# A change to a kernel

A Trainium2 kernel in raw Bass. Each change is traced through the code before it is run; then its result is given, and at the end why.

## The inputs

From the reference program:

~~~python
D_MODEL = 1024
BATCH = 1
SEQ = 512
DEPTH = 2
MIX_WIDTH = D_MODEL
SSM_WIDTH = MIX_WIDTH // 2
POOL_WIDTH = MIX_WIDTH - SSM_WIDTH
SSM_GROUP = 16
SSM_GROUPS = SSM_WIDTH // SSM_GROUP
SSM_STATE = 64
POOL_WINDOWS = (2, 4, 8, 16)
POOL_GROUPS = 4
POOL_GROUP_WIDTH = POOL_WIDTH // POOL_GROUPS
PEER_HEADS = 8
PEER_N_KEYS = 128
PEER_N_EXPERTS = PEER_N_KEYS * PEER_N_KEYS
PEER_KEY_DIM = 256
PEER_HALF = PEER_KEY_DIM // 2
PEER_TOPK = 16
PEER_CHUNK = 128
RMS_EPS = 1e-6
DT_MIN = 1e-3
DT_MAX = 1e-1
kernel_name = 'hybrid_s5_pool_peer'
_drawn_inputs = setup_inputs
def setup_inputs(seed: int = 0) -> dict:
    key = jax.random.key(seed)
    ks = jax.random.split(key, 26)
    f32 = jnp.float32
    def nrm(k, shape, scale):
        return jax.random.normal(k, shape, f32) * scale
    def gain(k, shape):
        return 1.0 + 0.05 * jax.random.normal(k, shape, f32)
    nl, g, p, hh = DEPTH, SSM_GROUPS, SSM_STATE, SSM_GROUP
    x = jax.random.normal(ks[0], (BATCH, SEQ, D_MODEL), f32)
    norm_mix = gain(ks[1], (nl, D_MODEL))
    w_in = nrm(ks[2], (nl, D_MODEL, MIX_WIDTH), D_MODEL ** -0.5)
    a_re = -0.5 + 0.01 * jax.random.normal(ks[3], (nl, g, p), f32)
    a_im = math.pi * jnp.arange(p, dtype=f32) + 0.01 * jax.random.normal(ks[4], (nl, g, p), f32)
    log_dt = jax.random.uniform(ks[5], (nl, g), f32, math.log(DT_MIN), math.log(DT_MAX))
    b_re = nrm(ks[6], (nl, g, p, hh), (2 * hh) ** -0.5)
    b_im = nrm(ks[7], (nl, g, p, hh), (2 * hh) ** -0.5)
    c_re = nrm(ks[8], (nl, g, hh, p), (2 * p) ** -0.5)
    c_im = nrm(ks[9], (nl, g, hh, p), (2 * p) ** -0.5)
    d_skip = nrm(ks[10], (nl, g, hh), 1.0)
    w_glu = nrm(ks[11], (nl, SSM_WIDTH, SSM_WIDTH), SSM_WIDTH ** -0.5)
    b_glu = nrm(ks[12], (nl, SSM_WIDTH), 0.02)
    w_pool = nrm(ks[13], (nl, POOL_GROUPS, POOL_GROUP_WIDTH, POOL_GROUP_WIDTH), POOL_GROUP_WIDTH ** -0.5)
    pool_scale = gain(ks[14], (nl, POOL_WIDTH))
    g_out_ssm = gain(ks[15], (nl, SSM_WIDTH))
    g_out_pool = gain(ks[16], (nl, POOL_WIDTH))
    w_out = nrm(ks[17], (nl, MIX_WIDTH, D_MODEL), MIX_WIDTH ** -0.5)
    norm_ffn = gain(ks[18], (nl, D_MODEL))
    w_q = nrm(ks[19], (nl, D_MODEL, PEER_HEADS * PEER_KEY_DIM), D_MODEL ** -0.5)
    k1 = nrm(ks[20], (nl, PEER_N_KEYS, PEER_HALF), PEER_HALF ** -0.5)
    k2 = nrm(ks[21], (nl, PEER_N_KEYS, PEER_HALF), PEER_HALF ** -0.5)
    u_experts = nrm(ks[22], (nl, PEER_N_EXPERTS, D_MODEL), D_MODEL ** -0.5)
    v_experts = nrm(ks[23], (nl, PEER_N_EXPERTS, D_MODEL), PEER_HEADS ** -0.5)
    norm_final = gain(ks[24], (D_MODEL,))
    return {'x': x, 'norm_mix': norm_mix, 'w_in': w_in, 'a_re': a_re, 'a_im': a_im,
            'log_dt': log_dt, 'b_re': b_re, 'b_im': b_im, 'c_re': c_re, 'c_im': c_im,
            'd_skip': d_skip, 'w_glu': w_glu, 'b_glu': b_glu, 'w_pool': w_pool,
            'pool_scale': pool_scale, 'g_out_ssm': g_out_ssm, 'g_out_pool': g_out_pool,
            'w_out': w_out, 'norm_ffn': norm_ffn, 'w_q': w_q, 'k1': k1, 'k2': k2,
            'u_experts': u_experts, 'v_experts': v_experts, 'norm_final': norm_final}
def setup_inputs(seed=0):
    import zlib
    import numpy as np
    out = dict(_drawn_inputs(seed))
    spreads = {}
    factors = {'a_re': 8.0, 'b_glu': 3.921}
    for name, (base, spread) in spreads.items():
        noise = np.random.default_rng([zlib.crc32(name.encode()), seed]).standard_normal(out[name].shape)
        drawn = base * np.exp(spread * noise) if base else spread * noise
        out[name] = __import__('jax').numpy.asarray(drawn.astype(out[name].dtype))
    for name, factor in factors.items():
        out[name] = (out[name] * factor).astype(out[name].dtype)
    return out
~~~

## The kernel

This version passes the check below. Parts that the changes do not touch are left out, as marked.

~~~python
import math
from contextlib import ExitStack
import concourse.bass as bass
from concourse import mybir
F32 = mybir.dt.float32
I32 = mybir.dt.int32
U32 = mybir.dt.uint32
ALU = mybir.AluOpType
ACT = mybir.ActivationFunctionType
AX_X = mybir.AxisListType.X
P = 128
D = 1024
SEQ = 512
DEPTH = 2
TILES = SEQ // P
STEPS = DEPTH * TILES
KD = D // P
SSM = D // 2
CT = SSM // P
GROUP_CH = 16
STATE = 64
BLOCKS = (SSM // GROUP_CH) * STATE // P
BLOCK_CH = 2 * GROUP_CH
HALF = P // 2
WINDOWS = (2, 4, 8, 16)
HALO = 16
HEADS = 8
KEYS = 128
TOPK = 16
CHOICES = HEADS * TOPK
EXPERTS = KEYS * KEYS
EPS = 1e-6
PAIRS = HEADS // 2
PAIR = 2 * TOPK
SLOTS = 6
WIN_SLOTS = 3
DIAGS = 4
DOTS = 8
LOWEST = -3.0e38
ROUND = 12582912.0
TWO_PI_1 = 6.28125
TWO_PI_2 = 0.0019350051879882812
TWO_PI_3 = 2 * math.pi - TWO_PI_1 - TWO_PI_2
PI_BELOW = 3.1415925
QT, REST, CAND, LEFT, HOT, MISC = 1024, 1536, 1792, 2048, 2304, 2816
LAM_RE, LAM_IM, LOG_DT = 0, BLOCKS, 2 * BLOCKS
G_MIX = 3 * BLOCKS
D_SKIP = G_MIX + KD
B_GLU = D_SKIP + CT
P_SCALE = B_GLU + CT
G_SSM = P_SCALE + CT
G_POOL = G_SSM + CT
PARAMS = G_POOL + CT
BC = BLOCKS * GROUP_CH
def slot_plan():
    short = (-CHOICES % SLOTS) // 2
    while (CHOICES - short * (SLOTS - 2)) % SLOTS:
        short += 1
    full = (CHOICES - short * (SLOTS - 2)) // SLOTS
    rounds = [SLOTS] * (full - full // 4) + [SLOTS - 2] * short + [SLOTS] * (full // 4)
    slot_of = [j for n in rounds for j in range(n)]
    last = {j: j - SLOTS for j in range(SLOTS)}
    taken, takes, turn, turns = 0, [], [], {j: 0 for j in range(SLOTS)}
    for k, j in enumerate(slot_of):
        need = last[j] + 1 + SLOTS
        takes.append(max(0, need - taken))
        taken = max(taken, need)
        last[j] = k
        turn.append(turns[j])
        turns[j] += 1
    takes.append(CHOICES - taken)
    return slot_of, turn, turns, takes
SLOT_OF, TURN, TURNS, FREED = slot_plan()
def build(nc, x, win, wout, wglu, wpool, wq, keys, params, bc, gffn, gfinal, uv, x_state, out):
    ctx = ExitStack()
    with ctx:
        def sb(name, shape, dt=F32):
            return ctx.enter_context(nc.sbuf_tensor(name, shape, dt))
        def sem(name):
            return ctx.enter_context(nc.semaphore(name))
        wq_sb = sb("wq_sb", [P, KD, 2 * HEADS * KEYS])
        wout_sb = sb("wout_sb", [P, KD, D])
        wglu_sb = sb("wglu_sb", [P, CT, SSM])
        wpool_sb = sb("wpool_sb", [P, CT, P])
        keys_sb = sb("keys_sb", [P, 2, KEYS])
        par = sb("par", [P, PARAMS])
        gffn_sb = sb("gffn_sb", [P, D])
        slots = [sb(f"slot{j}", [P, 2 * D]) for j in range(SLOTS)]
        h_dot = sb("h_dot", [P, D])
        rows_of = sb("rows_of", [P, CHOICES], I32)
        gates = sb("gates", [P, CHOICES])
        dots = sb("dots", [P, DOTS])
        gelu_sb = sb("gelu_sb", [P, DOTS])
        diag = sb("diag", [P, DIAGS, P])
        x_pend = sb("x_pend", [P, D])
        x_front = sb("x_front", [P, D])
        h_next = sb("h_next", [P, D])
        hT = sb("hT", [P, KD, P])
        uT = sb("uT", [P, CT, P])
        poolT = sb("poolT", [P, CT, HALO + P])
# ... lines 101 to 113 left out
        hsum = sb("hsum", [P, 2])
        ident = sb("ident", [P, P])
        ones = sb("ones", [P, 1])
        mhalf = sb("mhalf", [P, TILES - 1])
        iota16 = sb("iota16", [P, TOPK])
        invcnt = sb("invcnt", [P, CT, HALO])
        acc = ctx.enter_context(nc.psum_tensor("acc", [P, D], F32))
        bank = ctx.enter_context(nc.psum_tensor("bank", [P, 4, 512], F32))
        ff = ctx.enter_context(nc.psum_tensor("ff", [P, 2, 512], F32))
        win_sb = [work[:, i * D:(i + 1) * D].rearrange("p (k n) -> p k n", k=KD) for i in range(WIN_SLOTS)]
        def piece(a, *shape):
            n = math.prod(shape)
            v = work[:, a:a + n]
            if len(shape) == 2:
                return v.rearrange("p (a b) -> p a b", a=shape[0])
            if len(shape) == 3:
                return v.rearrange("p (a b c) -> p a b c", a=shape[0], b=shape[1])
            return v
        final_in = sem("final_in")
        par_in = sem("par_in")
        bc_in = sem("bc_in")
        weights_in = sem("weights_in")
        wout_in = sem("wout_in")
        wq_in = sem("wq_in")
        x_in = sem("x_in")
        win_in = [sem(f"win_in{i}") for i in range(WIN_SLOTS)]
        row_in = [sem(f"row_in{j}") for j in range(SLOTS)]
        x_stored = sem("x_stored")
        out_stored = sem("out_stored")
        dve_own = sem("dve_own")
        act_own = sem("act_own")
        pool_own = sem("pool_own")
        consts_pe = sem("consts_pe")
        consts_act = sem("consts_act")
        consts_dve = sem("consts_dve")
        slot_free_pool = sem("slot_free_pool")
        idx_pool = sem("idx_pool")
        dot_act = sem("dot_act")
        gates_act = sem("gates_act")
        diag_pe = sem("diag_pe")
        diag_free_act = sem("diag_free_act")
        acc_dve = sem("acc_dve")
        mix_done_sp = sem("mix_done_sp")
        final_sp = sem("final_sp")
        acc_free_pe = sem("acc_free_pe")
        out_sp = sem("out_sp")
        sq_dve = sem("sq_dve")
        ms_pool = sem("ms_pool")
        rstd_dve = sem("rstd_dve")
        xn_pe = sem("xn_pe")
        hTp_dve = sem("hTp_dve")
        hT_pe = sem("hT_pe")
        win_used_sp = sem("win_used_sp")
        projA_act = sem("projA_act")
        projB_act = sem("projB_act")
        halo_act = sem("halo_act")
        uT_pe = sem("uT_pe")
        uT_dve = sem("uT_dve")
        poolT_dve = sem("poolT_dve")
        poolT_pe = sem("poolT_pe")
        bu_dve = sem("bu_dve")
        bu_free_pe = sem("bu_free_pe")
        s_pe = sem("s_pe")
        s_used_dve = sem("s_used_dve")
# ... lines 178 to 208 left out
        def _(sp):
            def load_win(m, layer):
                sp.dma_start(win_sb[m % WIN_SLOTS], win[layer, m]).then_inc(win_in[m % WIN_SLOTS], 16)
            def loads(f, layer, first, begin=False):
                if not begin:
                    sp.wait_ge(mix_done_sp, 1)
                    sp.sem_inc(mix_done_sp, -1)
                load_win(0, layer)
                if not begin:
                    sp.wait_ge(xfront_free_sp, 1)
                    sp.sem_inc(xfront_free_sp, -1)
                src = x_state if layer else x
                row = (f - layer * TILES) * P
                sp.dma_start(x_front[:, :], src[bass.ds(row, P), :]).then_inc(x_in, 16)
                if not begin:
                    sp.wait_ge(front_done_sp, 1)
                    sp.sem_inc(front_done_sp, -1)
# ... lines 226 to 242 left out
            def store(s, layer):
                sp.wait_ge(out_sp, 1)
                sp.sem_inc(out_sp, -1)
                row = (s - layer * TILES) * P
                sp.dma_start(x_state[bass.ds(row, P), :], x_pend[:, :]).then_inc(x_stored, 16)
                sp.wait_ge(x_stored, (s + 1) * 16)
                sp.sem_inc(xpend_free_dve, 1)
# ... lines 250 to 264 left out
            sp.sem_inc(front_done_sp, -1)
            sp.dma_start(final[0], gfinal).then_inc(final_in, 16)
            for t in range(TILES - 1):
                sp.dma_start(final[1 + t], x_state[t * P:(t + 1) * P, :]).then_inc(final_in, 16)
            sp.wait_ge(final_sp, 1)
            sp.sem_inc(final_sp, -1)
            for t in range(TILES - 1):
                sp.dma_start(out[t * P:(t + 1) * P, :], final[1 + t]).then_inc(out_stored, 16)
            sp.wait_ge(out_sp, 1)
            sp.sem_inc(out_sp, -1)
            sp.dma_start(out[(TILES - 1) * P:TILES * P, :], x_pend[:, :]).then_inc(out_stored, 16)
            sp.wait_ge(out_stored, 16 * TILES)
        @block.gpsimd
        def _(pool):
            def power(a, n):
                pool.wait_ge(ms_pool, 1)
                pool.sem_inc(ms_pool, -1)
                nc.gpsimd.tensor_tensor(stat[:, a + n:a + 2 * n], stat[:, a:a + n], mhalf[:, 0:n],
                                        ALU.pow).then_inc(rstd_dve, 1)
            def choices(a, b):
                for k in range(a, b):
                    if k % PAIR == 0:
                        pool.wait_ge(idx_pool, 1)
                        pool.sem_inc(idx_pool, -1)
                    if FREED[k]:
                        pool.wait_ge(slot_free_pool, FREED[k])
                        pool.sem_inc(slot_free_pool, -FREED[k])
                    nc.gpsimd.indirect_dma_start(
                        out=slots[SLOT_OF[k]][:, :], out_offset=None, in_=uv[:, :],
                        in_offset=bass.IndirectOffsetOnAxis(ap=rows_of[:, k:k + 1], axis=0),
                    ).then_inc(row_in[SLOT_OF[k]], 16)
            def step(more):
                if more:
                    choices(0, 14)
                    power(0, 1)
                    choices(14, 95)
                    power(4, 2)
                    choices(95, 103)
                    power(8, 1)
                    choices(103, CHOICES)
                else:
                    choices(0, 64)
                    power(12, TILES - 1)
                    choices(64, CHOICES)
            nc.gpsimd.memset(ident[:, :], 0.0).then_inc(pool_own, 1)
            pool.wait_ge(pool_own, 1)
            pool.sem_inc(pool_own, -1)
            nc.gpsimd.affine_select(out=ident[:, :], in_=ident[:, :], compare_op=ALU.not_equal, fill=1.0,
                                    base=0, pattern=[[-1, P]], channel_multiplier=1)
            nc.gpsimd.memset(ones[:, :], 1.0)
            nc.gpsimd.memset(mhalf[:, :], -0.5)
            nc.gpsimd.iota(iota16[:, :], pattern=[[1, TOPK]], base=0, channel_multiplier=0,
                           allow_small_or_imprecise_dtypes=True).then_inc(pool_own, 1)
            pool.wait_ge(pool_own, 1)
            pool.sem_inc(pool_own, -1)
            pool.sem_inc(consts_pe, 1)
            pool.sem_inc(consts_act, 1)
            pool.sem_inc(consts_dve, 1)
            pool.sem_inc(slot_free_pool, SLOTS)
            power(0, 1)
            power(4, 2)
            power(8, 1)
            for layer in range(DEPTH):
                s0 = layer * TILES
                with pool.Fori(s0, s0 + TILES - 1):
                    step(True)
                if layer + 1 < DEPTH:
                    step(True)
            step(False)
            power(18, 1)
        @block.scalar
        def _(act):
            def choices(a, b):
                for k in range(a, b):
                    d = k % DOTS
                    if k % PAIR == 0:
                        act.wait_ge(gates_act, 1)
                        act.sem_inc(gates_act, -1)
                    act.wait_ge(dot_act, 1)
                    act.sem_inc(dot_act, -1)
                    nc.scalar.activation(gelu_sb[:, d:d + 1], dots[:, d:d + 1], ACT.Gelu).then_inc(act_own, 1)
                    act.wait_ge(act_own, 1)
                    act.sem_inc(act_own, -1)
                    nc.scalar.activation(dots[:, d:d + 1], gelu_sb[:, d:d + 1], ACT.Copy, scale=gates[:, k:k + 1]).then_inc(act_own, 1)
                    act.wait_ge(act_own, 1)
                    act.sem_inc(act_own, -1)
                    act.wait_ge(diag_free_act, 1)
                    act.sem_inc(diag_free_act, -1)
                    nc.scalar.activation(diag[:, k % DIAGS, :], ident[:, :], ACT.Copy, scale=dots[:, d:d + 1]).then_inc(diag_pe, 1)
            def setup(layer):
                act.wait_ge(par_in, 16 * (layer + 1))
                nc.scalar.activation(small[:, 0, :], par[:, LOG_DT:LOG_DT + BLOCKS], ACT.Exp).then_inc(set_dve, 1)
                act.wait_ge(set_act, 1)
                act.sem_inc(set_act, -1)
                nc.scalar.activation(small[:, 3, :], small[:, 1, :], ACT.Exp).then_inc(act_own, 1)
                act.wait_ge(act_own, 1)
                act.sem_inc(act_own, -1)
                nc.scalar.activation(small[:, 4, :], small[:, 2, :], ACT.Sin, scale=0.5)
                nc.scalar.activation(small[:, 5, :], small[:, 2, :], ACT.Sin).then_inc(set_dve, 1)
            def square_x(f):
                act.wait_ge(x_in, 16 * (f + 1))
                nc.scalar.activation(h_next[:, :], x_front[:, :], ACT.Square, accum_out=stat[:, 2:3]).then_inc(sq_dve, 1)
            def ssm_input():
                act.wait_ge(projA_act, 1)
                act.sem_inc(projA_act, -1)
                nc.scalar.activation(uT[:, :, :], bank[:, 2, :].rearrange("p (a b) -> p a b", a=CT), ACT.Copy).then_inc(act_own, 1)
                act.wait_ge(act_own, 1)
                act.sem_inc(act_own, -1)
                act.sem_inc(uT_pe, 1)
                act.sem_inc(uT_dve, 1)
            def pool_input():
                act.wait_ge(projB_act, 1)
                act.sem_inc(projB_act, -1)
                act.wait_ge(halo_act, 1)
                act.sem_inc(halo_act, -1)
                nc.scalar.activation(poolT[:, :, HALO:], bank[:, 3, :].rearrange("p (a b) -> p a b", a=CT), ACT.Copy).then_inc(act_own, 1)
                act.wait_ge(act_own, 1)
                act.sem_inc(act_own, -1)
                act.sem_inc(poolT_dve, 1)
                act.sem_inc(poolT_pe, 1)
            def gelu_y():
                act.wait_ge(y_act, 1)
                act.sem_inc(y_act, -1)
                nc.scalar.activation(uT[:, :, :], uT[:, :, :], ACT.Gelu).then_inc(y1_pe, 1)
            def glu_gate():
                act.wait_ge(glu_act, 1)
                act.sem_inc(glu_act, -1)
                for n in range(CT):
                    last = nc.scalar.activation(piece(n * P, P), ff[:, 1, n * P:(n + 1) * P], ACT.Sigmoid,
                                                bias=par[:, B_GLU + n:B_GLU + n + 1])
                last.then_inc(sg_dve, 1)
            def square_mixed():
                act.wait_ge(xmid_act, 1)
                act.sem_inc(xmid_act, -1)
                nc.scalar.activation(h_next[:, :], x_front[:, :], ACT.Square, accum_out=stat[:, 10:11]).then_inc(sq_dve, 1)
            def h_turned():
                act.wait_ge(hT2_act, 1)
                act.sem_inc(hT2_act, -1)
                nc.scalar.activation(hT[:, :, :].rearrange("p a b -> p (a b)"),
                                     bank[:, 0:2, :].rearrange("p a b -> p (a b)"), ACT.Copy).then_inc(hT2_pe, 1)
            def query(h):
                act.wait_ge(q_act, 1)
                act.sem_inc(q_act, -1)
                nc.scalar.activation(piece(QT + 256 * (h % 2), 256), bank[:, 2 + h % 2, 0:256], ACT.Copy).then_inc(qT_pe, 1)
            def exp_scores(n):
                act.wait_ge(e_act, 1)
                act.sem_inc(e_act, -1)
                nc.scalar.activation(gates[:, n * PAIR:(n + 1) * PAIR], gates[:, n * PAIR:(n + 1) * PAIR], ACT.Exp).then_inc(e_dve, 1)
            def step(f, layer_f, first, more):
# ... lines 414 to 436 left out
                if more:
# ... lines 438 to 457 left out
                    exp_scores(0)
                    choices(120, CHOICES)
                else:
                    choices(29, CHOICES)
            act.wait_ge(consts_act, 1)
            act.sem_inc(consts_act, -1)
            act.sem_inc(diag_free_act, DIAGS - 1)
            square_x(0)
            setup(0)
            ssm_input()
            pool_input()
            gelu_y()
            glu_gate()
            square_mixed()
            h_turned()
            query(0)
            query(1)
            exp_scores(0)
            for layer in range(DEPTH):
                s0 = layer * TILES
                with act.Fori(s0, s0 + TILES - 1) as s:
                    step(s + 1, layer, False, True)
                if layer + 1 < DEPTH:
                    step(s0 + TILES, layer + 1, True, True)
            step(None, None, False, False)
        @block.tensor
        def _(pe):
            def choices(a, b):
                for k in range(a, b):
                    if k == 0:
                        pe.wait_ge(acc_free_pe, 1)
                        pe.sem_inc(acc_free_pe, -1)
                    pe.wait_ge(diag_pe, 1)
                    pe.sem_inc(diag_pe, -1)
                    nc.tensor.matmul(acc[:, 0:512], diag[:, k % DIAGS, :], slots[SLOT_OF[k]][:, D:D + 512],
                                     start=k == 0, stop=k == CHOICES - 1, skip_group_check=True).then_inc(diag_free_act, 1)
                    nc.tensor.matmul(acc[:, 512:1024], diag[:, k % DIAGS, :], slots[SLOT_OF[k]][:, D + 512:2 * D],
                                     start=k == 0, stop=k == CHOICES - 1, skip_group_check=True).then_inc(slot_free_pool, 1)
                if b == CHOICES:
                    pe.drain().then_inc(acc_dve, 1)
            def turn_maps():
                pe.wait_ge(bd_pe, 1)
                pe.sem_inc(bd_pe, -1)
                for ri in range(2):
                    for q in range(CT):
                        last = nc.tensor.transpose(bank[:, ri, q * P:(q + 1) * P],
                                                   h_next[:, ri * 512 + q * P:ri * 512 + (q + 1) * P], ident[:, :])
                last.then_inc(bdT_dve, 1)
            def turn_x():
                pe.wait_ge(xn_pe, 1)
                pe.sem_inc(xn_pe, -1)
                for k in range(KD):
                    last = nc.tensor.transpose(bank[:, k // 4, (k % 4) * P:(k % 4 + 1) * P],
                                               h_next[:, k * P:(k + 1) * P], ident[:, :])
                last.then_inc(hTp_dve, 1)
            def project(f, m):
                if m == 0:
                    pe.wait_ge(hT_pe, 1)
                    pe.sem_inc(hT_pe, -1)
                turns = (KD - m % WIN_SLOTS + WIN_SLOTS - 1) // WIN_SLOTS
                pe.wait_ge(win_in[m % WIN_SLOTS], (f * turns + m // WIN_SLOTS + 1) * 16)
                for k in range(KD):
                    last = nc.tensor.matmul(bank[:, 2 + m // CT, (m % CT) * P:(m % CT + 1) * P],
                                            win_sb[m % WIN_SLOTS][:, k, :], hT[:, k, :], start=k == 0, stop=k == KD - 1)
                    if k == 0 and 1 <= m <= KD - WIN_SLOTS:
# ... lines 523 to 527 left out
            def state_inputs(q):
# ... lines 529 to 536 left out
                for i in range(4):
                    for ri in range(2):
                        last = nc.tensor.matmul(bank[:, i, ri * P:(ri + 1) * P], bT[ri][32 * i:32 * i + 32, q, :],
                                                uT[32 * i:32 * i + 32, q, :], start=True, stop=True)
                last.then_inc(bu_dve, 1)
            def state_outputs(q):
# ... lines 543 to 545 left out
                for i in range(4):
                    for ri in range(2):
                        last = nc.tensor.matmul(ff[32 * i:32 * i + 32, 0, q * P:(q + 1) * P], cw[ri][:, 4 * q + i, :],
                                                work[:, a + ri * 512 + i * P:a + ri * 512 + (i + 1) * P],
                                                start=ri == 0, stop=ri == 1)
# ... lines 551 to 554 left out
            def glu(n):
                if n == 0:
                    pe.wait_ge(y1_pe, 1)
                    pe.sem_inc(y1_pe, -1)
                for k in range(CT):
                    last = nc.tensor.matmul(ff[:, 1, n * P:(n + 1) * P], wglu_sb[:, k, n * P:(n + 1) * P], uT[:, k, :],
                                            start=k == 0, stop=k == CT - 1)
                if n == CT - 1:
                    last.then_inc(glu_act, 1)
            def mix_pools(layer, first):
                pe.wait_ge(pooled_pe, 1)
                pe.sem_inc(pooled_pe, -1)
                if first:
                    pe.wait_ge(weights_in, 16 * 4 * (layer + 1))
                for g in range(CT):
                    last = nc.tensor.matmul(bank[:, 0, g * P:(g + 1) * P], wpool_sb[:, g, :], hT[:, CT + g, :],
                                            start=True, stop=True)
                last.then_inc(poolmix_dve, 1)
            def project_out(half, n, layer, first):
                if half == 1 and n == 0:
                    pe.wait_ge(mixB_pe, 1)
                    pe.sem_inc(mixB_pe, -1)
                    if first:
                        pe.wait_ge(wout_in, 16 * (layer + 1))
                dst = bank[:, 2 + n, :] if half == 1 else ff[:, n, :]
                for k in range(CT):
                    last = nc.tensor.matmul(dst, hT[:, half * CT + k, :], wout_sb[:, half * CT + k, n * 512:(n + 1) * 512],
                                            start=k == 0, stop=k == CT - 1)
                if half == 0 and n == 1:
                    last.then_inc(outA_dve, 1)
            def sums():
                pe.wait_ge(mixA_pe, 1)
                pe.sem_inc(mixA_pe, -1)
                for half, a in ((0, 512), (1, 1536)):
                    for k in range(CT):
                        last = nc.tensor.matmul(bank[:, 1, half:half + 1], work[:, a + k * P:a + (k + 1) * P], ones[:, :],
                                                start=k == 0, stop=k == CT - 1)
                last.then_inc(sums_dve, 1)
            def turn_h():
                pe.wait_ge(h_pe, 1)
                pe.sem_inc(h_pe, -1)
                for k in range(KD):
                    last = nc.tensor.transpose(bank[:, k // 4, (k % 4) * P:(k % 4 + 1) * P],
                                               h_next[:, k * P:(k + 1) * P], ident[:, :])
                last.then_inc(hT2_act, 1)
            def query(h, half):
                for k in range(KD):
                    last = nc.tensor.matmul(bank[:, 2 + h % 2, half * P:(half + 1) * P],
                                            wq_sb[:, k, (2 * h + half) * P:(2 * h + half + 1) * P], hT[:, k, :],
                                            start=k == 0, stop=k == KD - 1)
                if half == 1:
                    last.then_inc(q_act, 1)
            def scores(h, begin=False):
                pe.wait_ge(qT_pe, 1)
                pe.sem_inc(qT_pe, -1)
                if not begin:
                    pe.wait_ge(score_free_pe, 1)
                    pe.sem_inc(score_free_pe, -1)
                for half in range(2):
                    a = QT + 256 * (h % 2) + half * P
                    last = nc.tensor.matmul(ff[:, h % 2, half * P:(half + 1) * P], work[:, a:a + P], keys_sb[:, half, :],
                                            start=True, stop=True)
                last.then_inc(score_dve, 1)
            def step(f, layer_f, first, more):
# ... lines 619 to 630 left out
                scores(HEADS - 1)
                if not more:
                    choices(22, CHOICES)
                    return
                if first:
                    choices(22, 28)
# ... lines 637 to 687 left out
                scores(1)
                choices(112, CHOICES)
            pe.wait_ge(consts_pe, 1)
            pe.sem_inc(consts_pe, -1)
# ... lines 692 to 702 left out
                glu(n)
            mix_pools(0, True)
            project_out(1, 0, 0, True)
            project_out(1, 1, 0, True)
            sums()
            project_out(0, 0, 0, True)
            project_out(0, 1, 0, True)
            turn_h()
            pe.wait_ge(hT2_pe, 1)
            pe.sem_inc(hT2_pe, -1)
            pe.wait_ge(wq_in, 16)
            for h in range(2):
                query(h, 0)
                query(h, 1)
                scores(h, begin=True)
            for layer in range(DEPTH):
                s0 = layer * TILES
                with pe.Fori(s0, s0 + TILES - 1) as s:
                    step(s + 1, layer, False, True)
                if layer + 1 < DEPTH:
                    step(s0 + TILES, layer + 1, True, True)
            step(None, None, False, False)
        @block.vector
        def _(dve):
            V = nc.vector
            def tt(o, a, b, op):
                return V.tensor_tensor(o, a, b, op)
            def choices(s, a, b):
                for k in range(a, b):
                    j = SLOT_OF[k]
                    dve.wait_ge(row_in[j], (s * TURNS[j] + TURN[k] + 1) * 16)
                    V.tensor_tensor_reduce(out=slots[j][:, 0:D], in0=slots[j][:, 0:D], in1=h_dot[:, :],
                                           scale=1.0, scalar=0.0, op0=ALU.mult, op1=ALU.add,
                                           accum_out=dots[:, k % DOTS:k % DOTS + 1]).then_inc(dot_act, 1)
            def mean_square(src, dst, n, width):
                V.tensor_scalar(stat[:, dst:dst + n], stat[:, src:src + n], 1.0 / width, EPS, ALU.mult, ALU.add).then_inc(dve_own, 1)
                dve.wait_ge(dve_own, 1)
                dve.sem_inc(dve_own, -1)
                dve.sem_inc(ms_pool, 1)
            def add_experts():
                dve.wait_ge(acc_dve, 1)
                dve.sem_inc(acc_dve, -1)
                tt(x_pend[:, :], x_pend[:, :], acc[:, :], ALU.add).then_inc(dve_own, 1)
                dve.wait_ge(dve_own, 1)
                dve.sem_inc(dve_own, -1)
                dve.sem_inc(acc_free_pe, 1)
            def handover():
                V.tensor_copy(h_dot[:, :], h_next[:, :]).then_inc(dve_own, 1)
                dve.wait_ge(dve_own, 1)
                dve.sem_inc(dve_own, -1)
            def setup(layer):
                dt, lr, th, r, sh, s1, c1, ar, ai, zr, zi, t = (small[:, i, :] for i in range(12))
                lam_re, lam_im = par[:, LAM_RE:LAM_RE + BLOCKS], par[:, LAM_IM:LAM_IM + BLOCKS]
                dve.wait_ge(set_dve, 1)
                dve.sem_inc(set_dve, -1)
                dve.wait_ge(par_in, 16 * (layer + 1))
                tt(lr, lam_re, dt, ALU.mult)
                tt(th, lam_im, dt, ALU.mult).then_inc(dve_own, 1)
                dve.wait_ge(dve_own, 1)
                dve.sem_inc(dve_own, -1)
                V.tensor_scalar(t, th, 1.0 / (2 * math.pi), ROUND, ALU.mult, ALU.add).then_inc(dve_own, 1)
                dve.wait_ge(dve_own, 1)
                dve.sem_inc(dve_own, -1)
# ... lines 766 to 768 left out
                for part in (TWO_PI_1, TWO_PI_2, TWO_PI_3):
                    V.scalar_tensor_tensor(th, t, -part, th, ALU.mult, ALU.add).then_inc(dve_own, 1)
                    dve.wait_ge(dve_own, 1)
                    dve.sem_inc(dve_own, -1)
                V.tensor_scalar(th, th, PI_BELOW, -PI_BELOW, ALU.min, ALU.max).then_inc(dve_own, 1)
                dve.wait_ge(dve_own, 1)
                dve.sem_inc(dve_own, -1)
# ... lines 776 to 780 left out
                dve.sem_inc(dve_own, -1)
                V.tensor_scalar(c1, c1, -2.0, 1.0, ALU.mult, ALU.add).then_inc(dve_own, 1)
                dve.wait_ge(dve_own, 1)
                dve.sem_inc(dve_own, -1)
# ... lines 785 to 791 left out
                dve.sem_inc(dve_own, -1)
                tt(t, t, sh, ALU.add).then_inc(dve_own, 1)
                dve.wait_ge(dve_own, 1)
                dve.sem_inc(dve_own, -1)
# ... lines 796 to 802 left out
                dve.sem_inc(dve_own, -1)
                tt(zr, zr, sh, ALU.add).then_inc(dve_own, 1)
                dve.wait_ge(dve_own, 1)
                dve.sem_inc(dve_own, -1)
# ... lines 807 to 829 left out
                V.memset(cw[1][:, :, :], 0.0)
                for out_i, (p, q, op) in enumerate(((b_re, b_im, ALU.subtract), (b_im, b_re, ALU.add))):
                    tt(t1, p, zrb, ALU.mult)
                    tt(t2, q, zib, ALU.mult).then_inc(dve_own, 1)
# ... lines 834 to 853 left out
                while n < HALF:
# ... lines 855 to 868 left out
                    dve.sem_inc(dve_own, -1)
                    tt(tab_s[:, :, n:2 * n], m1, m2, ALU.add).then_inc(dve_own, 1)
                    dve.wait_ge(dve_own, 1)
                    dve.sem_inc(dve_own, -1)
# ... lines 873 to 880 left out
            def keep_x():
                dve.wait_ge(xpend_free_dve, 1)
                dve.sem_inc(xpend_free_dve, -1)
                V.tensor_copy(x_pend[:, :], x_front[:, :]).then_inc(dve_own, 1)
                dve.wait_ge(dve_own, 1)
                dve.sem_inc(dve_own, -1)
                dve.sem_inc(xfront_free_sp, 1)
            def square_x():
                dve.wait_ge(sq_dve, 1)
                dve.sem_inc(sq_dve, -1)
                mean_square(2, 0, 1, D)
            def halo(first):
                if first:
                    V.memset(poolT[:, :, 0:HALO], 0.0).then_inc(dve_own, 1)
                    dve.wait_ge(dve_own, 1)
                    dve.sem_inc(dve_own, -1)
                else:
                    V.tensor_copy(poolT[:, :, 0:HALO], poolT[:, :, P:P + HALO]).then_inc(dve_own, 1)
                    dve.wait_ge(dve_own, 1)
                    dve.sem_inc(dve_own, -1)
                dve.sem_inc(halo_act, 1)
            def normed(f):
                dve.wait_ge(rstd_dve, 1)
                dve.sem_inc(rstd_dve, -1)
                dve.wait_ge(x_in, 16 * (f + 1))
                V.tensor_scalar(h_next[:, :], x_front[:, :], stat[:, 1:2], None, ALU.mult).then_inc(xn_pe, 1)
            def turned_x():
                dve.wait_ge(hTp_dve, 1)
                dve.sem_inc(hTp_dve, -1)
                gain = par[:, G_MIX:G_MIX + KD].unsqueeze(2).broadcast_to([P, KD, P])
                tt(hT[:, :, :], bank[:, 0:2, :].rearrange("p a (b c) -> p (a b) c", c=P), gain, ALU.mult).then_inc(hT_pe, 1)
            def tabs(q):
                return [t[:, 4 * q:4 * q + 4, :].unsqueeze(2).broadcast_to([P, 4, 2, HALF]) for t in (tab_c, tab_s)]
            def spaces(q):
                a = (q % 2) * D
                return piece(a, 4, 2, HALF), piece(2048, 4, 2, HALF), piece(a + 512, 4, 2, HALF), piece(2560, 4, 2, HALF)
            def scan(q, half):
                re, re_out, im, im_out = spaces(q)
                for i in range(4):
                    b = 4 * q + i
                    decay = small[:, 3, b:b + 1].broadcast_to([P, HALF])
                    V.tensor_tensor_scan(re_out[:, i, half, :], decay, re[:, i, half, :], state[:, 0, b:b + 1],
                                         ALU.mult, ALU.add)
                    last = V.tensor_tensor_scan(im_out[:, i, half, :], decay, im[:, i, half, :], state[:, 1, b:b + 1],
                                                ALU.mult, ALU.add)
                last.then_inc(dve_own, 1)
                dve.wait_ge(dve_own, 1)
                dve.sem_inc(dve_own, -1)
            def turn_back(q):
# ... lines 930 to 937 left out
                A, B, C, E = spaces(q)
# ... lines 939 to 949 left out
            def first_half(q):
                A, B, C, E = spaces(q)
# ... lines 952 to 963 left out
                tt(state[:, 0, 4 * q:4 * q + 4], hand[:, 0, :], hand[:, 1, :], ALU.subtract)
                tt(state[:, 1, 4 * q:4 * q + 4], hand[:, 2, :], hand[:, 3, :], ALU.add).then_inc(dve_own, 1)
                dve.wait_ge(dve_own, 1)
                dve.sem_inc(dve_own, -1)
            def second_half(q):
                scan(q, 1)
                A, B, C, E = spaces(q)
                tc, ts = tabs(q)
                tt(A, tc, B, ALU.mult)
                tt(C, ts, E, ALU.mult).then_inc(dve_own, 1)
                dve.wait_ge(dve_own, 1)
                dve.sem_inc(dve_own, -1)
            def turn_forth(q):
                A, B, C, E = spaces(q)
# ... lines 978 to 982 left out
                dve.sem_inc(dve_own, -1)
                tt(C, E, B, ALU.add).then_inc(dve_own, 1)
                dve.wait_ge(dve_own, 1)
                dve.sem_inc(dve_own, -1)
# ... lines 987 to 991 left out
            def skip():
                tt(uT[:, :, :], uT[:, :, :], par[:, D_SKIP:D_SKIP + CT].unsqueeze(2).broadcast_to([P, CT, P]), ALU.mult).then_inc(dve_own, 1)
                dve.wait_ge(dve_own, 1)
                dve.sem_inc(dve_own, -1)
            def ssm_output():
                dve.wait_ge(y_dve, 1)
                dve.sem_inc(y_dve, -1)
                tt(uT[:, :, :], uT[:, :, :], ff[:, 0, :].rearrange("p (a b) -> p a b", a=CT), ALU.add).then_inc(y_act, 1)
            L = HALO + P
            sums = [poolT[:, :, :], piece(1024, CT, L), piece(1600, CT - 1, L), piece(2032, CT - 2, L), piece(2320, 1, L)]
            def windows():
                dve.wait_ge(poolT_dve, 1)
                dve.sem_inc(poolT_dve, -1)
                for n, w in enumerate(WINDOWS):
                    lag = w // 2
                    prev = sums[n] if n == 0 else sums[n][:, 1:, :]
                    tt(sums[n + 1][:, :, w - 1:], prev[:, :, w - 1:], prev[:, :, w - 1 - lag:L - lag], ALU.add).then_inc(dve_own, 1)
                    dve.wait_ge(dve_own, 1)
                    dve.sem_inc(dve_own, -1)
# ... lines 1011 to 1024 left out
            def pool_output():
                dve.wait_ge(poolmix_dve, 1)
                dve.sem_inc(poolmix_dve, -1)
                yp = piece(1024, CT, P)
                tt(yp, bank[:, 0, :].rearrange("p (a b) -> p a b", a=CT),
                   par[:, P_SCALE:P_SCALE + CT].unsqueeze(2).broadcast_to([P, CT, P]), ALU.mult).then_inc(dve_own, 1)
                dve.wait_ge(dve_own, 1)
                dve.sem_inc(dve_own, -1)
                tt(piece(1536, CT, P), yp, yp, ALU.mult)
                tt(hT[:, CT:2 * CT, :], yp, par[:, G_POOL:G_POOL + CT].unsqueeze(2).broadcast_to([P, CT, P]),
                   ALU.mult).then_inc(mixB_pe, 1)
            def gated():
                dve.wait_ge(sg_dve, 1)
                dve.sem_inc(sg_dve, -1)
                tt(uT[:, :, :], uT[:, :, :], piece(0, CT, P), ALU.mult).then_inc(dve_own, 1)
                dve.wait_ge(dve_own, 1)
                dve.sem_inc(dve_own, -1)
                tt(piece(512, CT, P), uT[:, :, :], uT[:, :, :], ALU.mult)
                tt(hT[:, 0:CT, :], uT[:, :, :], par[:, G_SSM:G_SSM + CT].unsqueeze(2).broadcast_to([P, CT, P]),
                   ALU.mult).then_inc(mixA_pe, 1)
            def head_squares():
                dve.wait_ge(sums_dve, 1)
                dve.sem_inc(sums_dve, -1)
                V.tensor_scalar(stat[:, 4:6], bank[:, 1, 0:2], 1.0 / SSM, EPS, ALU.mult, ALU.add).then_inc(dve_own, 1)
                dve.wait_ge(dve_own, 1)
                dve.sem_inc(dve_own, -1)
                dve.sem_inc(ms_pool, 1)
            def residual():
# ... lines 1053 to 1056 left out
                V.scalar_tensor_tensor(x_front[:, :], ff[:, :, :].rearrange("p a b -> p (a b)"), stat[:, 6:7],
                                       x_front[:, :], ALU.mult, ALU.add).then_inc(dve_own, 1)
                dve.wait_ge(dve_own, 1)
                dve.sem_inc(dve_own, -1)
                V.scalar_tensor_tensor(x_front[:, :], bank[:, 2:4, :].rearrange("p a b -> p (a b)"), stat[:, 7:8],
                                       x_front[:, :], ALU.mult, ALU.add).then_inc(dve_own, 1)
                dve.wait_ge(dve_own, 1)
                dve.sem_inc(dve_own, -1)
                dve.sem_inc(xmid_act, 1)
                dve.sem_inc(mix_done_sp, 1)
            def square_mixed(layer, first):
                if first:
                    dve.wait_ge(weights_in, 16 * 4 * (layer + 1))
                dve.wait_ge(sq_dve, 1)
                dve.sem_inc(sq_dve, -1)
                mean_square(10, 8, 1, D)
            def normed_mixed():
                dve.wait_ge(rstd_dve, 1)
                dve.sem_inc(rstd_dve, -1)
                V.scalar_tensor_tensor(h_next[:, :], x_front[:, :], stat[:, 9:10], gffn_sb[:, :], ALU.mult, ALU.mult).then_inc(dve_own, 1)
                dve.wait_ge(dve_own, 1)
                dve.sem_inc(dve_own, -1)
                dve.sem_inc(h_pe, 1)
            def top_keys(h):
# ... lines 1081 to 1084 left out
                V.max(v16[:, 0, 0:8], sc[0])
                V.max(v16[:, 1, 0:8], sc[1]).then_inc(dve_own, 1)
                dve.wait_ge(dve_own, 1)
                dve.sem_inc(dve_own, -1)
# ... lines 1089 to 1095 left out
                V.max(v16[:, 0, 8:16], rest[0])
                V.max(v16[:, 1, 8:16], rest[1]).then_inc(dve_own, 1)
                dve.wait_ge(dve_own, 1)
                dve.sem_inc(dve_own, -1)
            def top_pairs(h):
# ... lines 1101 to 1104 left out
                tt(piece(CAND, TOPK, TOPK), v16[:, 0, :].unsqueeze(2).broadcast_to([P, TOPK, TOPK]),
                   v16[:, 1, :].unsqueeze(1).broadcast_to([P, TOPK, TOPK]), ALU.add).then_inc(dve_own, 1)
                dve.wait_ge(dve_own, 1)
                dve.sem_inc(dve_own, -1)
                V.max(best[:, h, 0:8], cand).then_inc(dve_own, 1)
                dve.wait_ge(dve_own, 1)
                dve.sem_inc(dve_own, -1)
# ... lines 1112 to 1114 left out
                dve.sem_inc(dve_own, -1)
                V.max(best[:, h, 8:16], left).then_inc(dve_own, 1)
                dve.wait_ge(dve_own, 1)
                dve.sem_inc(dve_own, -1)
# ... lines 1119 to 1121 left out
            def lookup(n, side):
# ... lines 1123 to 1144 left out
                dve.sem_inc(dve_own, -1)
                V.tensor_reduce(row, hot, AX_X, ALU.add).then_inc(dve_own, 1)
                dve.wait_ge(dve_own, 1)
                dve.sem_inc(dve_own, -1)
            def first_ids(n):
                lookup(n, 0)
                g3 = gates[:, n * PAIR:(n + 1) * PAIR].rearrange("p (h k) -> p h k", h=2)
                tt(g3, best[:, 2 * n:2 * n + 2, :], best[:, 2 * n:2 * n + 2, 0:1].broadcast_to([P, 2, TOPK]), ALU.subtract).then_inc(dve_own, 1)
                dve.wait_ge(dve_own, 1)
                dve.sem_inc(dve_own, -1)
                dve.sem_inc(e_act, 1)
            def second_ids(n, layer):
                lookup(n, 1)
                row0, row1 = piece(MISC + 96, PAIR), piece(MISC + 96 + PAIR, PAIR)
                V.tensor_scalar(row0, row0, float(KEYS), float(layer * EXPERTS), ALU.mult, ALU.add).then_inc(dve_own, 1)
                dve.wait_ge(dve_own, 1)
                dve.sem_inc(dve_own, -1)
                tt(rows_of[:, n * PAIR:(n + 1) * PAIR], row0, row1, ALU.add).then_inc(dve_own, 1)
                dve.wait_ge(dve_own, 1)
                dve.sem_inc(dve_own, -1)
# ... lines 1165 to 1167 left out
                g3 = gates[:, n * PAIR:(n + 1) * PAIR].rearrange("p (h k) -> p h k", h=2)
                V.tensor_reduce(hsum[:, :], g3, AX_X, ALU.add).then_inc(dve_own, 1)
                dve.wait_ge(dve_own, 1)
                dve.sem_inc(dve_own, -1)
# ... lines 1172 to 1178 left out
            def finished_tiles():
                dve.wait_ge(final_in, 16 * TILES)
                for t in range(TILES - 1):
                    V.tensor_tensor_reduce(out=final[4], in0=final[1 + t], in1=final[1 + t], scale=1.0, scalar=0.0,
                                           op0=ALU.mult, op1=ALU.add, accum_out=stat[:, 20 + t:21 + t]).then_inc(dve_own, 1)
                    dve.wait_ge(dve_own, 1)
                    dve.sem_inc(dve_own, -1)
                mean_square(20, 12, TILES - 1, D)
            def scale_finished():
                dve.wait_ge(rstd_dve, 1)
                dve.sem_inc(rstd_dve, -1)
                for t in range(TILES - 1):
                    V.scalar_tensor_tensor(final[1 + t], final[1 + t], stat[:, 15 + t:16 + t], final[0],
                                           ALU.mult, ALU.mult).then_inc(dve_own, 1)
                    dve.wait_ge(dve_own, 1)
                    dve.sem_inc(dve_own, -1)
                dve.sem_inc(final_sp, 1)
# ... lines 1196 to 1311 left out
            for n, w in enumerate(WINDOWS):
                V.tensor_scalar(invcnt[:, n, :], iota16[:, :], 1.0, float(w), ALU.add, ALU.min).then_inc(dve_own, 1)
                dve.wait_ge(dve_own, 1)
                dve.sem_inc(dve_own, -1)
# ... lines 1316 to 1358 left out
            V.tensor_tensor_reduce(out=h_dot[:, :], in0=x_pend[:, :], in1=x_pend[:, :], scale=1.0,
                                   scalar=0.0, op0=ALU.mult, op1=ALU.add, accum_out=stat[:, 23:24]).then_inc(dve_own, 1)
            dve.wait_ge(dve_own, 1)
            dve.sem_inc(dve_own, -1)
            mean_square(23, 18, 1, D)
            dve.wait_ge(rstd_dve, 1)
            dve.sem_inc(rstd_dve, -1)
            V.scalar_tensor_tensor(x_pend[:, :], x_pend[:, :], stat[:, 19:20], final[0], ALU.mult, ALU.mult).then_inc(dve_own, 1)
            dve.wait_ge(dve_own, 1)
            dve.sem_inc(dve_own, -1)
            dve.sem_inc(out_sp, 1)
def kernel(x, norm_mix, w_in, a_re, a_im, log_dt, b_re, b_im, c_re, c_im, d_skip, w_glu, b_glu, w_pool,
# ... lines 1371 to 1379 left out
    def rows(w, k):
        l, d, n = w.shape
        return w.reshape(l, k, d // k, n).transpose(0, 2, 1, 3)
    def states(a):
        return a.reshape(DEPTH, BLOCKS, P).transpose(0, 2, 1)
    def channels(a, k):
        return a.reshape(DEPTH, k, P).transpose(0, 2, 1)
    def maps(a):
        return a.reshape(DEPTH, BLOCKS, P, GROUP_CH).transpose(0, 2, 1, 3).reshape(DEPTH, P, BC)
# ... lines 1389 to 1408 left out
    for name, a in arrays.items():
        a = np.ascontiguousarray(a)
        in_map[f"{name}_dram"] = a
        args.append(nc.dram_tensor(f"{name}_dram", a.shape, F32, kind="ExternalInput").ap())
    args.append(nc.dram_tensor("x_state_dram", (SEQ, D), F32, kind="Internal").ap())
    args.append(nc.dram_tensor("out_dram", (SEQ, D), F32, kind="ExternalOutput").ap())
# ... lines 1415 to 1418 left out
~~~

## The check

Each version is built for the chip and then run in the instruction-level simulator with its race detector on. The run must end, and the outputs must be finite and agree with the reference within bounds. A version can fail by a data race, a semaphore race, a deadlock, NaN or inf, wrong values, a read of memory that it has not written, or a refusal by the build. The simulator fills memory that was never written with NaN and refuses most reads of bytes that still belong to an earlier tile.

## Change 1, to the kernel above

~~~diff
--- before.py
+++ after.py
@@ -52,25 +52,28 @@
 G_POOL = G_SSM + CT
 PARAMS = G_POOL + CT
 BC = BLOCKS * GROUP_CH
+DVE_SUMS = (6, 10, 14, 18, 22, 26, 30, 32, 34, 36, 38, 40, 42, 90, 93, 96)
+SUM_LAG = 2
+DIAG_OF = {k: n % DIAGS for n, k in enumerate(k for k in range(CHOICES) if k not in DVE_SUMS)}
 def slot_plan():
-    short = (-CHOICES % SLOTS) // 2
+    short = 0
     while (CHOICES - short * (SLOTS - 2)) % SLOTS:
         short += 1
     full = (CHOICES - short * (SLOTS - 2)) // SLOTS
     rounds = [SLOTS] * (full - full // 4) + [SLOTS - 2] * short + [SLOTS] * (full // 4)
     slot_of = [j for n in rounds for j in range(n)]
     last = {j: j - SLOTS for j in range(SLOTS)}
-    taken, takes, turn, turns = 0, [], [], {j: 0 for j in range(SLOTS)}
+    taken, by_pe, by_dve, turn, turns = -SLOTS, [], [], [], [0] * SLOTS
     for k, j in enumerate(slot_of):
-        need = last[j] + 1 + SLOTS
-        takes.append(max(0, need - taken))
-        taken = max(taken, need)
+        freed = range(taken, max(taken, last[j] + 1))
+        by_dve.append(sum(c in DVE_SUMS for c in freed))
+        by_pe.append(len(freed) - by_dve[-1])
+        taken = freed.stop
         last[j] = k
         turn.append(turns[j])
         turns[j] += 1
-    takes.append(CHOICES - taken)
-    return slot_of, turn, turns, takes
-SLOT_OF, TURN, TURNS, FREED = slot_plan()
+    return slot_of, turn, turns, by_pe, by_dve
+SLOT_OF, TURN, TURNS, FREED, FREED_DVE = slot_plan()
 def build(nc, x, win, wout, wglu, wpool, wq, keys, params, bc, gffn, gfinal, uv, x_state, out):
     ctx = ExitStack()
     with ctx:
@@ -147,6 +150,8 @@
         consts_act = sem("consts_act")
         consts_dve = sem("consts_dve")
         slot_free_pool = sem("slot_free_pool")
+        slot_free_by_dve_pool = sem("slot_free_by_dve_pool")
+        scale_dve = sem("scale_dve")
         idx_pool = sem("idx_pool")
         dot_act = sem("dot_act")
         gates_act = sem("gates_act")
@@ -289,6 +294,9 @@
                     if FREED[k]:
                         pool.wait_ge(slot_free_pool, FREED[k])
                         pool.sem_inc(slot_free_pool, -FREED[k])
+                    if FREED_DVE[k]:
+                        pool.wait_ge(slot_free_by_dve_pool, FREED_DVE[k])
+                        pool.sem_inc(slot_free_by_dve_pool, -FREED_DVE[k])
                     nc.gpsimd.indirect_dma_start(
                         out=slots[SLOT_OF[k]][:, :], out_offset=None, in_=uv[:, :],
                         in_offset=bass.IndirectOffsetOnAxis(ap=rows_of[:, k:k + 1], axis=0),
@@ -348,9 +356,12 @@
                     nc.scalar.activation(dots[:, d:d + 1], gelu_sb[:, d:d + 1], ACT.Copy, scale=gates[:, k:k + 1]).then_inc(act_own, 1)
                     act.wait_ge(act_own, 1)
                     act.sem_inc(act_own, -1)
+                    if k in DVE_SUMS:
+                        act.sem_inc(scale_dve, 1)
+                        continue
                     act.wait_ge(diag_free_act, 1)
                     act.sem_inc(diag_free_act, -1)
-                    nc.scalar.activation(diag[:, k % DIAGS, :], ident[:, :], ACT.Copy, scale=dots[:, d:d + 1]).then_inc(diag_pe, 1)
+                    nc.scalar.activation(diag[:, DIAG_OF[k], :], ident[:, :], ACT.Copy, scale=dots[:, d:d + 1]).then_inc(diag_pe, 1)
             def setup(layer):
                 act.wait_ge(par_in, 16 * (layer + 1))
                 nc.scalar.activation(small[:, 0, :], par[:, LOG_DT:LOG_DT + BLOCKS], ACT.Exp).then_inc(set_dve, 1)
@@ -487,11 +498,13 @@
                     if k == 0:
                         pe.wait_ge(acc_free_pe, 1)
                         pe.sem_inc(acc_free_pe, -1)
+                    if k in DVE_SUMS:
+                        continue
                     pe.wait_ge(diag_pe, 1)
                     pe.sem_inc(diag_pe, -1)
-                    nc.tensor.matmul(acc[:, 0:512], diag[:, k % DIAGS, :], slots[SLOT_OF[k]][:, D:D + 512],
+                    nc.tensor.matmul(acc[:, 0:512], diag[:, DIAG_OF[k], :], slots[SLOT_OF[k]][:, D:D + 512],
                                      start=k == 0, stop=k == CHOICES - 1, skip_group_check=True).then_inc(diag_free_act, 1)
-                    nc.tensor.matmul(acc[:, 512:1024], diag[:, k % DIAGS, :], slots[SLOT_OF[k]][:, D + 512:2 * D],
+                    nc.tensor.matmul(acc[:, 512:1024], diag[:, DIAG_OF[k], :], slots[SLOT_OF[k]][:, D + 512:2 * D],
                                      start=k == 0, stop=k == CHOICES - 1, skip_group_check=True).then_inc(slot_free_pool, 1)
                 if b == CHOICES:
                     pe.drain().then_inc(acc_dve, 1)
@@ -727,6 +740,14 @@
             V = nc.vector
             def tt(o, a, b, op):
                 return V.tensor_tensor(o, a, b, op)
+            def add_row(k):
+                dve.wait_ge(scale_dve, 1)
+                dve.sem_inc(scale_dve, -1)
+                V.scalar_tensor_tensor(x_pend[:, :], slots[SLOT_OF[k]][:, D:2 * D], dots[:, k % DOTS:k % DOTS + 1],
+                                       x_pend[:, :], ALU.mult, ALU.add).then_inc(dve_own, 1)
+                dve.wait_ge(dve_own, 1)
+                dve.sem_inc(dve_own, -1)
+                dve.sem_inc(slot_free_by_dve_pool, 1)
             def choices(s, a, b):
                 for k in range(a, b):
                     j = SLOT_OF[k]
@@ -734,6 +755,8 @@
                     V.tensor_tensor_reduce(out=slots[j][:, 0:D], in0=slots[j][:, 0:D], in1=h_dot[:, :],
                                            scale=1.0, scalar=0.0, op0=ALU.mult, op1=ALU.add,
                                            accum_out=dots[:, k % DOTS:k % DOTS + 1]).then_inc(dot_act, 1)
+                    if k - SUM_LAG in DVE_SUMS:
+                        add_row(k - SUM_LAG)
             def mean_square(src, dst, n, width):
                 V.tensor_scalar(stat[:, dst:dst + n], stat[:, src:src + n], 1.0 / width, EPS, ALU.mult, ALU.add).then_inc(dve_own, 1)
                 dve.wait_ge(dve_own, 1)
~~~

### Trace

1. The diff, hunk by hunk.
   - Constants: `DVE_SUMS` (16 choices), `SUM_LAG = 2`, and `DIAG_OF`, which numbers the other choices modulo 4.
   - `slot_plan`: `short` starts at 0, the credit count is split into `by_pe` and `by_dve`, `turns` becomes a list, and the trailing entry goes.
   - Two semaphores: `slot_free_by_dve_pool` and `scale_dve`.
   - GpSimd: a second conditional wait before each gather.
   - ScalarE: for a `DVE_SUMS` choice it signals `scale_dve` and builds no diagonal; otherwise it writes `diag[:, DIAG_OF[k], :]`.
   - TensorE: skips those choices; the others read `DIAG_OF[k]` into `acc`.
   - VectorE: `add_row` adds slot half times `dots` into `x_pend`; `choices` calls it two choices later.

2. Slot plan. Formerly `short` started at (-128 % 6)//2 = 2, and 120 % 6 = 0. Now 128 % 6 = 2 and 124 % 6 = 4, then short = 2 gives 0. Again short = 2, full = 20: fifteen rounds of six (k 0 to 89), two of four (90 to 97), five of six (98 to 127). `TURNS` holds the same values, so the `row_in` targets are unchanged.

3. Credits by hand.
   - k=0: `taken` = -6, `last[0]` = -6, freed = {-6}, by_pe 1. k=0 to 5 use the six credits of `pool.sem_inc(slot_free_pool, SLOTS)`.
   - k=6 frees {0}. k=12 frees {6}, a DVE choice: by_pe 0, by_dve 1.
   - k=93 leaves `taken` = 88. k=94 has last 90: freed {88, 89, 90}, by_pe 2, by_dve 1. k=97 frees {93}, DVE. k=100 frees {96}, DVE.
   - k=102 and 103 (last 88 and 89) free nothing new. k=127 has last 121, so `taken` ends at 122.
   
   Choices 122 to 127 carry into the next step; none is in `DVE_SUMS`, and the next k=0 to 5 each take one from `slot_free_pool`. Per step TensorE gives 112 and GpSimd takes 6 + 106 = 112; VectorE gives 16 and GpSimd takes 16. The dropped last entry was 128 - 128 = 0 and every printed use is `FREED[k]` with k below 128.

4. Can a credit stand for the wrong choice? Each semaphore has one incrementing engine, and each engine releases in ascending k. GpSimd takes both kinds in ascending order, so the nth credit is the nth choice of that kind. Closed.

5. Diagonal ring. There are 112 entries per step, and 112 % 4 = 0, so the numbering continues across steps. ScalarE starts with three credits, and the nth write waits for the first matmul of entry n-3. The Trainium skill states that matmuls start and complete in program order, so both matmuls of entry n-4 are over. Skipped choices neither take nor give `diag_free_act` or `diag_pe`: `continue` stands before the waits on both engines. Closed.

6. PSUM group. `start=k == 0` and `stop=k == CHOICES - 1` need 0 and 127 to stay on TensorE; neither is in `DVE_SUMS`. The `acc_free_pe` wait stands ahead of the `continue`, and the drain stands after the loop. The accumulation still starts and ends.

7. `dots` under reuse. Choice k uses column k % 8, rewritten by dot k+8. For a DVE choice ScalarE waits `act_own` after the scaled write and then raises `scale_dve`; `add_row(k)` runs at dot k+2 and waits `dve_own`, ahead of dot k+8. For a TensorE choice next to a DVE one, say k=8 with 10 in DVE: the gather of 16 waits for DVE's 10, but the gather of 14 already waited for TensorE's 8, which follows its diagonal and thus the read of `dots`. In the short rounds, dot 102 rewrites column 94 % 8, and gather 98 waited for 94. Ordered everywhere.

8. The row itself. `dve.wait_ge(row_in[j], ...)` for k precedes dot k, and `add_row` is later on the same engine. The slot is released only after `dve_own`, so the next gather cannot overwrite a row being read. Each `dve_own` increment is met by its wait at once; no stray count remains. The operands are two SBUF tensors starting at partition 0 and a [P,1] scalar, fp32, which is the form `residual` prints. No quadrant mismatch exists.

9. `x_pend`. It is written by `keep_x`, `add_row`, `add_experts` and the last `V.scalar_tensor_tensor` of the VectorE block, each followed by a `dve_own` wait, and SP reads it only after `out_sp`. `keep_x` must precede `add_row(6)`, which falls at dot 8. Would it be later in the DVE step? Those lines (1196 to 1311) are left out. GpSimd's `choices(0, 14); power(0, 1)` places the square of the next x early, and that x is loaded only after `xfront_free_sp` from `keep_x`, so `keep_x` is early; its exact place is not visible. If earlier, the sum is the same up to fp32 rounding order.

10. Deadlock. `add_row(k)` makes VectorE at dot k+2 wait for ScalarE at choice k. Formerly dot k+6 already depended on ScalarE's k through the slot, so the coupling is tighter by about four choices. ScalarE's work between choices is partly left out, so whether some ScalarE wait needs a later VectorE line cannot be settled.
    The printed GpSimd side: `choices(14, 95)` must issue k=94, which needs DVE's 90, given at dot 92, before `power(4, 2)`, which VectorE's `residual` awaits. The old code demanded dots through 90 before that point; the new one demands 92. Likewise k=12 needs dot 8 before `power(0, 1)`, and k=100 needs dot 98 before `power(8, 1)`. Each exceeds the old demand by one or two choices. Rows through 94, 13 and 102 are available, so VectorE placements exist that satisfy all three; the actual ones are unseen.

11. Short rounds in isolation. `add_row(90)` at dot 92 needs row 92, whose slot was freed by 86. `add_row(93)` at dot 95 needs row 95, freed by 91, after gather 94 took 90. `add_row(96)` at dot 98 needs row 98, freed by 94, and gather 97 took 93. No circle among the printed lines.

12. Other side effects. `gates` for a DVE choice are read by ScalarE before `scale_dve`, so later rewrites by VectorE stay ordered. SBUF does not grow. All 16 sums lie inside a step, the last at dot 98, so `add_experts` sees all of them.

13. Weighing: credits, rings and data orders close on printed lines. The riskiest new access is the read and write of `x_pend` in `add_row`, closed by the `dve_own` wait and by the early `keep_x`. The leftover risk is a hang from the tighter lag at an unseen step boundary. The forecast is a pass.

Verdict before the run: it passes the check (chance of passing: 71 in 100).

### Result

The version passed the check.

## Why change 1 passed

A near version failed with a data race:

~~~text
RaceCondition: Single-core race (core 0)
READ(x_pend) without proper synchronization with prior op WRITE(x_pend) which is DVE instruction #542, but this READ is only synchronized with DVE instructions through #541.
Prior Instruction I-13530 : DVE TensorScalarPtr out=[dt.float32@x_pend_set:[[1024, 128], [1, 1024]]] in=[dt.float32@slot0_set+1024:[[2048, 128], [1, 1024]], dt.float32@dots_set+6:[[8, 128], [1, 1]], dt.float32@x_pend_set:[[1024, 128], [1, 1024]]] op0=AluOpType.mult reverse0=False op1=AluOpType.add reverse1=False apply_transpose=False is_tensor_scalar_addr=False is_scalar_tensor_tensor=True is_tensor_tensor_scan=False negate_second_output=False  update:S[slot_free_by_dve_pool]++1
[cut]
~~~

From that version to this one:

~~~diff
--- before.py
+++ after.py
@@ -745,5 +745,8 @@
                 dve.sem_inc(scale_dve, -1)
                 V.scalar_tensor_tensor(x_pend[:, :], slots[SLOT_OF[k]][:, D:2 * D], dots[:, k % DOTS:k % DOTS + 1],
-                                       x_pend[:, :], ALU.mult, ALU.add).then_inc(slot_free_by_dve_pool, 1)
+                                       x_pend[:, :], ALU.mult, ALU.add).then_inc(dve_own, 1)
+                dve.wait_ge(dve_own, 1)
+                dve.sem_inc(dve_own, -1)
+                dve.sem_inc(slot_free_by_dve_pool, 1)
             def choices(s, a, b):
                 for k in range(a, b):
~~~

The place most likely to break was the running sum in `x_pend`. `add_row` reads and writes that buffer, and the next reader is another VectorE instruction: a later `add_row`, or `tt(x_pend[:, :], x_pend[:, :], acc[:, :], ALU.add)` in `add_experts`.

Program order on VectorE does not make this safe. The Trainium skill's VectorE page says the pipeline drain between two such operations does not make a same-engine read-after-write safe, and that a semaphore does. Here `.then_inc(dve_own, 1)` followed by `dve.wait_ge(dve_own, 1)` holds VectorE until the sum has landed. Only then does `dve.sem_inc(slot_free_by_dve_pool, 1)` release the slot to GpSimd.

The near version put `slot_free_by_dve_pool` directly on the instruction and had no wait. Its message shows exactly that: the prior write is I-13530, a DVE TensorScalarPtr into `x_pend` with `update:S[slot_free_by_dve_pool]++1`, which is DVE instruction #542, and the later read is synchronized only through #541. The reading instruction is cut from the message; a later VectorE access of `x_pend` is likely. The differing lines are the `dve_own` increment, its wait and decrement, and the separate release.

On a chip. No chip run of this version is shown, and a pass in the simulator leaves that open.

The trace in hindsight. The forecast was right. Step 9 decided it: "each followed by a `dve_own` wait", which step 13 names as the closing line. The counts hold on recount: 15, 2 and 5 rounds give 90 + 8 + 30 = 128, TensorE gives 112 credits and VectorE 16.

Step 10 is false: "Formerly dot k+6 already depended on ScalarE's k through the slot, so the coupling is tighter by about four choices" is not general. In the short rounds slots return after four choices (dot 94 reuses the slot of 90), so for 90, 93 and 96 the tightening is about two.

Step 8 is false where it calls two SBUF tensors with a [P,1] scalar "the form `residual` prints": both instructions of `residual` take their first tensor from PSUM (`ff` and `bank`), and printed lines of that form are, for example, in `normed_mixed` and `scale_finished`. Step 4 is also not exact in "Each semaphore has one incrementing engine": `slot_free_pool` gets its first six credits from GpSimd itself, through `pool.sem_inc(slot_free_pool, SLOTS)`. Neither slip changes the conclusion of its step.

Steps 9 and 10 left the place of `keep_x` and the step interleaving to left-out lines. The pass settles both for the simulator: no hang and no misplaced copy.

To carry over. When a change adds a VectorE accumulation into an SBUF buffer that VectorE itself reads next, check that its completion is waited for on VectorE; a semaphore that only another engine awaits does not by itself order that read.
